# A change to a kernel

A Trainium2 kernel in Tile. Each change is traced through the code before it is run; then its result is given, and at the end why.

## The inputs

From the reference program:

~~~python
D_MODEL = 1024
BATCH = 1
SEQ = 1024
DEPTH = 1
N_HEADS = 8
HEAD_DIM = 64
ATT_WIDTH = N_HEADS * HEAD_DIM
PATTERNS = ((128, 1), (512, 4), (2048, 16))
SSM_GROUPS = 16
SSM_GROUP_CH = 16
SSM_WIDTH = SSM_GROUPS * SSM_GROUP_CH
SSM_STATE = 64
D_FF = 2048
CONV_W = 3
IN_WIDTH = 3 * ATT_WIDTH + SSM_WIDTH + 2 * D_MODEL
EPS = 1e-6
NEG_INF = -1e30
kernel_name = "gated_dilated_attn_s5_hybrid_block"
_drawn_inputs = setup_inputs
def setup_inputs(seed: int = 0) -> dict:
    key = jax.random.key(seed)
    ks = jax.random.split(key, 32)
    f32 = jnp.float32
    L, D, G, N, C = DEPTH, D_MODEL, SSM_GROUPS, SSM_STATE, SSM_GROUP_CH
    nrm = lambda k, shape, sc: jax.random.normal(k, shape, f32) * sc
    inp = {}
    inp["x"] = nrm(ks[0], (BATCH, SEQ, D), 1.0)
    inp["c"] = nrm(ks[1], (BATCH, D), 1.0)
    inp["w_ada"] = nrm(ks[2], (L, D, 6 * D), 0.5 * D ** -0.5)
    inp["b_ada"] = nrm(ks[3], (L, 6 * D), 0.02)
    inp["g_mix"] = 1.0 + nrm(ks[4], (L, D), 0.02)
    inp["w_in"] = nrm(ks[5], (L, D, IN_WIDTH), D ** -0.5)
    inp["b_gate"] = nrm(ks[6], (L, 2 * D), 0.02)
    inp["a_re"] = -0.5 + nrm(ks[7], (L, G, N), 0.01)
    inp["a_im"] = jnp.pi * jnp.arange(N, dtype=f32)[None, None, :] + nrm(ks[8], (L, G, N), 0.01)
    inp["log_dt"] = jax.random.uniform(ks[9], (L, G), f32, math.log(1e-3), math.log(1e-1))
    inp["b_re"] = nrm(ks[10], (L, G, N, C), (2 * C) ** -0.5)
    inp["b_im"] = nrm(ks[11], (L, G, N, C), (2 * C) ** -0.5)
    inp["c_re"] = nrm(ks[12], (L, G, C, N), (2 * N) ** -0.5)
    inp["c_im"] = nrm(ks[13], (L, G, C, N), (2 * N) ** -0.5)
    inp["d_skip"] = nrm(ks[14], (L, SSM_WIDTH), 1.0)
    inp["w_glu"] = nrm(ks[15], (L, SSM_WIDTH, SSM_WIDTH), SSM_WIDTH ** -0.5)
    inp["b_glu"] = nrm(ks[16], (L, SSM_WIDTH), 0.02)
    inp["w_proj_att"] = nrm(ks[17], (L, ATT_WIDTH, D), ATT_WIDTH ** -0.5)
    inp["w_proj_ssm"] = nrm(ks[18], (L, SSM_WIDTH, D), SSM_WIDTH ** -0.5)
    inp["w_out"] = nrm(ks[19], (L, D, D), D ** -0.5)
    inp["g_ffn"] = 1.0 + nrm(ks[20], (L, D), 0.02)
    inp["w_up"] = nrm(ks[21], (L, D, 2 * D_FF), D ** -0.5)
    inp["w_conv"] = nrm(ks[22], (L, CONV_W, D_FF), CONV_W ** -0.5)
    inp["b_conv"] = nrm(ks[23], (L, D_FF), 0.02)
    inp["w_down"] = nrm(ks[24], (L, D_FF, D), D_FF ** -0.5)
    inp["g_final"] = 1.0 + nrm(ks[25], (D,), 0.02)
    return inp
def setup_inputs(seed=0):
    import zlib
    import numpy as np
    out = dict(_drawn_inputs(seed))
    spreads = {}
    factors = {'b_ada': 3.139,
     'g_mix': 8.0,
     'b_gate': 8.0,
     'a_re': 64.0,
     'a_im': 64.0,
     'log_dt': 64.0,
     'b_re': 64.0,
     'b_im': 64.0,
     'c_re': 64.0,
     'c_im': 64.0,
     'b_glu': 30.879,
     'g_ffn': 8.0,
     'b_conv': 23.106,
     'g_final': 7.808}
    for name, (base, spread) in spreads.items():
        noise = np.random.default_rng([zlib.crc32(name.encode()), seed]).standard_normal(out[name].shape)
        drawn = base * np.exp(spread * noise) if base else spread * noise
        out[name] = __import__('jax').numpy.asarray(drawn.astype(out[name].dtype))
    for name, factor in factors.items():
        out[name] = (out[name] * factor).astype(out[name].dtype)
    return out
~~~

## The kernel

This version passes the check below. Parts that the changes do not touch are left out, as marked.

~~~python
import math
from contextlib import ExitStack
import numpy as np
import concourse.bass as bass
import concourse.tile as tile
from concourse import mybir
from concourse.masks import make_identity
F32 = mybir.dt.float32
R32 = mybir.dt.float32r
AF = mybir.ActivationFunctionType
OP = mybir.AluOpType
PSUM = bass.MemoryType.PSUM
P = 128
D = 1024
S = 1024
KT = D // P
HF = 512
NH = 8
HD = 64
G = 16
NS = 64
C = 16
ND = KT // 2
T = 8
J = S // T
DFF = 2048
FT = DFF // P
NS4 = 4
GROWN = 1
# ... lines 30 to 37 stand in the diff
LOP = (4, 5, 6, 7)
# ... lines 39 to 53 stand in the diff
DOTS = ((5, 3), (5, 6), (6, 1), (6, 3), (7, 2), (7, 2), (7, 3), (7, 5))
POOL_DOTS = (4,)
STATS = ((7, 0),)
A2PACE, A2AHEAD, A2DELAY = 8.0, 2, 0.0
LEAD, FILL_PACE, SCORE_PACE = 9, 1.55, 1.2
SLOW_PACE, LAST_PACE, SLOW_END = 1.52, 0.5, 60
S5_LAG, S5_Y = 2.0, 2.0
C_BADA, C_GMIX, C_GFFN, C_GFIN, C_BGATE, C_BGLU, C_BCONV, C_WCONV = 0, 48, 56, 64, 72, 88, 90, 106
NCOL = 154
TWO_PI = 2.0 * math.pi
PI_1 = 6.28125
PI_2 = float(np.float32(np.round((TWO_PI - PI_1) * 2 ** 20) / 2 ** 20))
PI_3 = TWO_PI - PI_1 - PI_2
MAGIC = 1.5 * 2.0 ** 23
PI_IN = 3.1415925
class Weights:
    def __init__(self, b, items):
        self.b, self.items = b, items
        self.raw, self.done, self.nl, self.ns = {}, {}, 0, 0
        self.slow, self.pending, self.held, self.second = False, None, {}, 0
        self.wide = self.limit = len(items)
    def _load_to(self, n):
        b = self.b
        while self.nl < min(n, self.limit):
            ap, cols = self.items[self.nl]
            second = self.nl % 2 == 1 and self.nl >= self.second
            if self.held.get(second, -1) >= self.ns:
                break
# ... lines 82 to 89 left out
    def _split_to(self, n):
        b, nc = self.b, self.b.nc
        while self.ns < min(n, len(self.items)):
            self.finish()
            self._load_to(self.ns + 1)
            cols = self.items[self.ns][1]
            raw = self.raw.pop(self.ns)
            if self.ns >= self.small and ((self.ns - self.small) % 3 == 0 or self.wide + 2 <= self.ns < self.wide + 4 or
                                          self.ns >= len(self.items) - 2):
                w = b.A([P, 2, 1024], R32, "whA")
            else:
                w = b.whl.tile([P, 2, 1024], R32, name="whl", tag="whl")
# ... lines 102 to 109 left out
    def _parts(self, w, raw, cols, lo, step, n):
        nc = self.b.nc
        for c in range(0, cols, step):
            cs = slice(c, c + step)
# ... lines 114 to 118 left out
    def finish(self):
        if self.pending is not None:
            self.b.drain(self.pending)
            for _ in self.pending:
# ... lines 123 to 131 left out
class Builder:
    def __init__(self, tc, I, O):
        self.tc, self.nc, self.I, self.O = tc, tc.nc, I, O
        self.clock = 0.0
        self.bg = []
    def unit(self, us):
        self.clock += us
        for t in list(self.bg):
# ... lines 140 to 144 left out
    def spawn(self, gen, delay=0.0):
        self.bg.append([gen, self.clock + delay])
    def drain(self, *gens):
        for t in list(self.bg):
            if not gens or t[0] in gens:
                for _ in t[0]:
# ... lines 151 to 167 left out
    def group(self, ps, w, kt, X, hf, c0=0):
# ... lines 169 to 173 left out
    def part(self, ps, w, x, cs):
        for k in range(KT // 2):
            xh, xl = x(k)
            ws = slice(k * P, (k + 1) * P)
# ... lines 178 to 182 left out
def body(tc, I, O, dbg=None):
    b = Builder(tc, I, O)
    nc = tc.nc
    with ExitStack() as ctx:
        ctx.enter_context(tc.manual_schedule())
        cst = ctx.enter_context(tc.tile_pool(name="cst", bufs=1))
        b.whl = ctx.enter_context(tc.tile_pool(name="whl", bufs=2))
# ... lines 190 to 201 left out
        KL = [pkl.tile([P, 2, S], R32, name=f"KL{i}") for i in range(2)]
# ... lines 203 to 208 left out
        xs = [b.B([P, S], F32, "xk") if k < 6 else pg1.tile([P, S], F32, name=f"x{k}") for k in range(KT)]
        spar = cst.tile([P, 3, G], F32, name="spar")
        items = []
        for p in range(1, 4):
            items += [(I["wq"][p], 1024), (I["wk"][p], 1024)]
        items += [(I["wus"][1], 1024)]
        i_att = len(items) + 5
        att_order = "g0 g1 g2 p0 p1 p2 g3 p3 g4 p4 g5 p5 g6 p6 g7 p7".split()
        for it in att_order:
            m = int(it[1])
            items += [(I["wga"][m], 1024) if it[0] == "g" else (I["wpa"][m], 512)]
        i_mrg = len(items)
        merge_order = "g0 g1 g2 glu g3 g4 p0 g5 p2 g6 p4 g7 p6".split()
        for it in merge_order:
            items += [(I["wglu"], 512) if it == "glu" else (I["wgs"][int(it[1])], 1024) if it[0] == "g" else
                      (I["wps"][int(it[1]) // 2], 512)]
        i_out = len(items)
        items += [(I["wout"][m], 1024) for _ in range(2) for m in range(KT)]
        i_up = len(items)
        items += [(I["wup"][j], 1024) for j in (0, FT // 2, FT, FT + FT // 2)]
        W = Weights(b, items)
# ... lines 230 to 244 left out
        for _ in range(WARM):
            nc.tensor.matmul(wps[:, :P], b.nones, b.nones, start=True, stop=True)
        halves = [slice(0, HF), slice(HF, S)]
        rr = pg1.tile([P, S], F32, name="rr")
        rows, raws = {}, {}
        def load_row(j):
            if j % 2 == 0:
                page = b.A([P, 2, D], F32, "ada")
                rows[j], rows[j + 1] = page[:, 0], page[:, 1]
            nc.sync.dma_start(rows[j], I["wada"][j * P:(j + 1) * P])
        def load_w(i):
            t = b.raw.tile([P, 1024], F32, name="wraw", tag="wraw") if i % 2 else \
                pg1.tile([P, 1024], F32, name="wvx", tag="wvx")
            src = I["w0"][i] if i < 4 else I["wv"][i - 4]
            for cs in halves if i == 0 else [slice(0, 1024)]:
                nc.sync.dma_start(t[:, cs], src[:, cs])
            raws[i] = t
        def split_w(i):
            raw = raws.pop(i)
            w = b.whl.tile([P, 2, 1024], R32, name="whl", tag="whl") if i in (0, 1, 5) else b.A([P, 2, 1024], R32, "whA")
            for cs in halves if i == 0 else [slice(0, 1024)]:
                nc.scalar.activation(w[:, 0, cs], raw[:, cs], AF.Copy)
                nc.gpsimd.tensor_sub(w[:, 1, cs], raw[:, cs], w[:, 0, cs].bitcast(F32))
                if i == 0:
                    xg_hi(0, [halves[1]] if cs.start == 0 else [])
            return w
        def xg_hi(k, parts):
            if k not in xg:
                xg[k] = b.A([P, 2, S], R32, "xg")
# ... lines 274 to 292 left out
        sqp = b.A([P, 2, S], F32, "sq")
        b0 = {k: b.ps(tag) for k, tag in zip(((1, 0), (2, 0), (0, 0), (3, 0), (1, 1), (2, 1), (0, 1)),
                                             ("s", "s", "t", "t", "mm", "mm", "o"))}
        w0, xg = [], {}
        def prep_a(k):
            row_dot(KT + k)
            nc.vector.tensor_scalar(gs1[:, k:k + 1], mod[:, KT + k:KT + k + 1], 1.0, cols[:, C_GMIX + k:C_GMIX + k + 1],
                                    op0=OP.add, op1=OP.mult)
            if k == 0:
                xg_hi(0, halves[:1])
            if k % 2 == 0:
                w0.append(split_w(k // 2))
            if k:
                xg_hi(k, [slice(0, S)])
# ... lines 307 to 310 left out
        def prep_b(k):
            for hs in halves if k == 0 else [slice(0, S)]:
                nc.vector.scalar_tensor_tensor(xg[k][:, 1, hs], xs[k][:, hs], gs1[:, k:k + 1],
                                               xg[k][:, 0, hs].bitcast(F32), op0=OP.mult, op1=OP.subtract)
        newton = {}
        def stats(h2):
            sps = b.ps("o")
            nc.tensor.matmul(sps, b.nones, sqp[:, 0, halves[h2]], start=True, stop=True)
            newton[h2] = rsqrt_of(b, rr[:, halves[h2]], sps)
            next(newton[h2])
        late = {}
        for fn, at in ((row_dot, DOTS), (stats, STATS)):
            for a, kn in enumerate(at):
                late.setdefault(kn, []).insert(0, (fn, a))
# ... lines 325 to 328 left out
        for k in range(KT):
# ... lines 330 to 333 left out
            elif k < 7:
# ... lines 335 to 340 left out
            elif k == 6:
# ... lines 342 to 344 left out
            for n, ((t, hf), ps) in enumerate(b0.items()):
                w = w0[k // 2][:, :, o + t * P:o + (t + 1) * P]
                for fn, a in late.get((k, n), []):
                    fn(a)
                b.mm3(ps, w[:, 0], w[:, 1], xg[k][:, 0, halves[hf]], xg[k][:, 1, halves[hf]], k == 0, k == KT - 1)
# ... lines 350 to 354 left out
        for e in range(2):
            page = b.A([P, 4, HF], F32, "t0")
            for j in range(4):
                t0[2 * e + j // 2, j % 2] = page[:, j]
        del page
        def scale_r(*ii):
            for i in ii:
                nc.vector.tensor_mul(t0[i], b0.pop(i), rr[:, halves[i[1]]])
        def u_a(k, hf):
            hs = halves[hf]
            mod_a(nc, u[k][:, 0, hs], xs[k][:, hs], xs[k][:, hs], gs1[:, k:k + 1], rr[:, hs], mod[:, k:k + 1])
        def u_b(k, hf):
            hs = halves[hf]
# ... lines 368 to 378 left out
        list(newton[0])
# ... lines 380 to 387 left out
        u.append(b.A([P, 2, S], R32, "u"))
        u_half(0, 0, (1, 0))
        u.append(b.A([P, 2, S], R32, "u"))
# ... lines 391 to 403 left out
        def add_bias0(t, hf):
            x = t0.pop((t, hf))
            nc.gpsimd.tensor_scalar(x, x, 1.0, bias0[:, t:t + 1], op0=OP.mult, op1=OP.add)
# ... lines 407 to 410 left out
        def put_v(t):
            if not V:
                V.extend(b.A([P, 8, 2, P], R32, "V") for _ in range(4))
            src = vps[t].rearrange("p (h d) -> p h d", h=8)
            for p in range(4):
                nc.scalar.activation(V[p][:, t, :, 0:HD], src[:, 2 * p:2 * p + 2], AF.Copy)
            yield
            for p in range(4):
                nc.vector.tensor_sub(V[p][:, t, :, HD:P], src[:, 2 * p:2 * p + 2], V[p][:, t, :, 0:HD].bitcast(F32))
        def qk_tiles(p):
            qs = b.A([P, 2, S], R32, "QS")
            kh = b.A([P, 2, S], R32, "KH")
            QK[p] = (qs, kh, KL[p % 2])
        def put_q(p, hf, ps):
            qs, hs = QK[p][0], halves[hf]
# ... lines 426 to 428 left out
            nc.vector.scalar_tensor_tensor(qs[64:128, 0, hs], ps[0:64], -0.125, qs[0:64, 0, hs].bitcast(F32),
                                           op0=OP.mult, op1=OP.subtract)
            yield 1.3
            nc.vector.scalar_tensor_tensor(qs[0:64, 1, hs], ps[64:128], -0.125, qs[64:128, 1, hs].bitcast(F32),
                                           op0=OP.mult, op1=OP.subtract)
        def put_k(p, hf, ps):
            (_, kh, kl), hs = QK[p], halves[hf]
# ... lines 436 to 452 left out
        for hf in range(2):
            for k in range(KT):
                if hf == 0:
                    if k % 2 == 0 and k < 6:
                        wv.append(split_w(5 + k // 2))
                        if k == 0:
                            load_w(7)
                    if 1 < k + 1 < KT:
                        u.append(b.A([P, 2, S], R32, "u"))
# ... lines 462 to 464 left out
                    if k == 2:
                        list(newton[1])
# ... lines 467 to 471 left out
                else:
# ... lines 473 to 481 left out
                    list(put)
# ... lines 483 to 505 left out
        for t in range(4, 8):
            list(put_v(t))
        for x in us0:
            put_us(*x)
        t0.clear()
# ... lines 511 to 514 left out
        def gen_qk(p):
            i = iw + 2 * (p - 1)
            qk_tiles(p)
            for j, put in enumerate((put_q, put_k)):
# ... lines 519 to 541 left out
        def gen_3a():
            for n, it in enumerate(att_order):
# ... lines 544 to 548 left out
                if it[0] == "g" and m % 2 == 0:
                    Tm.append(b.A([P, 2, S], F32, "Tm"))
                tm = Tm[m // 2][:, m % 2]
                for hf in range(2):
                    hs = slice(hf * HF, (hf + 1) * HF)
# ... lines 554 to 590 left out
        def load_h(m):
            ht = b.B([P, S], F32, "h") if m < 6 else b.E([P, S], F32, "h")
            nc.sync.dma_start(ht, I["xT"][m])
            h.append(ht)
        merged, sgs = [], {}
        def gate_ssm(m, wg):
            if m % 2 == 0:
                page = b.A([P, 2, S], F32, "sg")
                sgs[m], sgs[m + 1] = page[:, 0], page[:, 1]
# ... lines 600 to 607 left out
        lows = []
        def proj_ssm(m, wp, c0):
            mt = b.A([P, 2, S], R32, "merged")
            merged.append(mt)
            sig = sgs.pop(m)
            for hf in range(2):
                hs = slice(hf * HF, (hf + 1) * HF)
# ... lines 615 to 622 left out
                else:
                    for fn in lows:
                        fn()
                    lows[:] = [lambda mt=mt, t=t, hs=hs: nc.vector.tensor_sub(mt[:, 1, hs], t, mt[:, 0, hs].bitcast(F32))]
        def gen_ada():
            order = list(range(16, 24)) + list(range(32, 40))
            ld = []
            for n in range(len(order) + 2):
                if n < len(order):
                    ld.append(b.B([P, D], F32, "adaB"))
# ... lines 633 to 639 left out
        def gen_ada2(j0, pace, ahead):
            page = b.A([P, 2, D], F32, "cpage")
            load_c(b, page[:, 0])
            ld = []
            def load():
                ld.append(b.A([P, 2, D], F32, "ada2"))
# ... lines 646 to 652 left out
            c2 = silu_of(b, page)
# ... lines 654 to 660 left out
        for n, it in enumerate(merge_order):
# ... lines 662 to 674 left out
            elif it[0] == "g":
# ... lines 676 to 688 left out
        for fn in lows:
            fn()
        add_bias(16, 24)
        add_bias(32, 40)
        nc.vector.scalar_tensor_tensor(gs2, mod[:, 32:40], 1.0, cols[:, C_GFFN:C_GFFN + KT], op0=OP.add, op1=OP.mult)
        p3.close()
        zs.clear()
        u.clear()
        Tm.clear()
# ... lines 698 to 706 left out
        rawx = ctx.enter_context(tc.tile_pool(name="rawx", bufs=1))
        acc = b.E([P, S], F32, "acc2")
        X, ops, diff = {}, {}, {}
        def op_new(name):
            ops[name] = [b.A([P, 2, 2, HF], R32, "op") for _ in range(2)]
# ... lines 712 to 714 left out
        def op_hi(name, k, src):
            nc.scalar.activation(op(name)(k)[0], src, AF.Copy)
        def op_lo(name, k, src, eng):
            hi, lo = op(name)(k)
            eng.tensor_sub(lo, src, hi.bitcast(F32))
        hd = [b.dram.tile([P, S], F32, name=f"hd{k}") for k in range(KT)]
# ... lines 721 to 725 left out
        def residual(src, x, m, gate, hs, first, last):
            nc.vector.scalar_tensor_tensor(x, src, mod[:, gate + m:gate + m + 1], x, op0=OP.mult, op1=OP.add)
# ... lines 728 to 732 left out
            if last:
                ends.setdefault(hs.start, []).append(sq)
            else:
                (nc.vector if gate == 40 and m % ND >= LATE_ACC else nc.gpsimd).tensor_add(acc[:, hs], sq, acc[:, hs])
        def norm2(n, hf, tiles, low):
            hs = halves[hf]
            if n < KT:
                nc.vector.scalar_tensor_tensor(tiles[n][2], h[n][:, hs], gs2[:, n:n + 1], acc[:, hs],
                                               op0=OP.mult, op1=OP.mult)
# ... lines 742 to 745 left out
            if n >= LAG2:
                op_lo(*tiles[n - LAG2], nc.gpsimd if n - LAG2 in low else nc.vector)
        def gen_u2a():
            hs = halves[0]
# ... lines 750 to 758 left out
        def gen_u2b():
            v = nc.vector
            hs = halves[1]
# ... lines 762 to 774 left out
            op_new("T2")
            for k in range(4):
# ... lines 777 to 780 left out
                op_hi("T2", k, x22[k])
                op_lo("T2", k, x22[k], nc.gpsimd)
                yield T2P
            diff.update(T1=x11, T3=x12, T4=x21)
# ... lines 785 to 787 left out
                op_hi(name, k, diff[name][k])
        def more_lo(name):
            for k in range(4):
                op_lo(name, k, diff[name][k], nc.vector)
        def gen_ada1(j0, pace):
            page = b.A([P, 2, D], F32, "ada1")
            load_c(b, page[:, 0])
            yield 6.0
            nc.scalar.activation(page[:, 0], page[:, 0], AF.Silu)
            for j in range(j0, j0 + 8):
                nc.sync.dma_start(page[:, 1], I["wada"][j * P:(j + 1) * P])
                yield pace
                ada_dot(nc, mod, j, page[:, 1], page[:, 0])
            add_bias(j0, j0 + 8)
        for hf in range(2):
            for m in range(KT):
                i = i_out + hf * KT + m
                w = W.get(i)
                W.prefetch(i + 3)
                if hf == 0 and m + 2 < KT:
                    load_h(m + 2)
                ps = b.ps("mm" if m % 2 else "s")
                b.run(b.group(ps, w, KT, M, hf))
                residual(ps, h[m][:, halves[hf]], m, 16, halves[hf], m == 0, m == KT - 1)
            if hf == 0:
                b.drain(ga2)
            b.spawn(gen_u2b() if hf else gen_u2a(), U2B if hf else U2A)
# ... lines 815 to 830 stand in the diff
                for j in (1, 2):
                    nc.vector.scalar_tensor_tensor(c[:, :j], edge[:, e, 2 - j:], wc[j], c[:, :j], op0=OP.mult, op1=OP.add)
            def act(c):
                lag.append(lambda: nc.scalar.activation(c, c, AF.Silu))
# ... lines 835 to 851 stand in the diff
            if r == KT - 1:
                return
            yield 3.0 if r else SPY
            yield from sums(r, f4)
        def late_sums(r):
            f4 = b.A([P, 4, HF], F32, "f")
            nc.sync.dma_start(f4, fq[r // NS4][0][:, :, r % NS4])
            yield 6.0
            yield from sums(r, f4)
        def sums(r, f4):
            x11, x12, x21, x22 = [f4[:, i] for i in range(4)]
            for o, x, y in ((x11, x12, x11), (x12, x22, x12), (x22, x22, x11), (x21, x21, x22)):
                nc.vector.tensor_sub(o, x, y)
                yield 1.5
            nc.sync.dma_start(fq[r // NS4][1][:, :, r % NS4], f4)
        NU, NB = FT - 2, FT - 2 + ND
        NP = NB + ND
        start = lambda n: 7 * n - 2 * max(n - NB, 0)
        raws, half, scr, sw = {}, {}, {}, {}
        count = [0]
        def source(n, e):
            if n < NU:
                return I["wup"][n % 2 * FT + 1 + n // 2 + e * FT // 2]
            return I["wdn"][(n - NU) % ND + e * ND][:, (n - NU) // ND * 1024:][:, :1024]
        def raw_tile(i):
            pool, tag = ((b.raw, "wraw"), (b.raw2, "wraw2"), (rawx, "wraw3"), (rawx, "wraw4"))[i]
            return pool.tile([P, 1024], F32, name=tag, tag=tag)
        def load_pair(n):
            raws[n] = [raw_tile(n % 2 * 2 + e) for e in range(2)]
            for e in range(2):
                nc.sync.dma_start(raws[n][e], source(n, e))
        def load_one(n):
            raws[n] = [raw_tile(n - NU)]
            nc.sync.dma_start(raws[n][0], source(n, 0))
        def add(n, name):
            a11, a12, a21, a22 = [raws[n][e][:, q * HF:(q + 1) * HF] for e in range(2) for q in range(2)]
            v = nc.vector
            if n not in scr:
                scr[n] = b.whl.tile([P, 4, HF], F32, name="scr", tag="whl")
            if name == "s2":
                v.tensor_add(scr[n][:, 0], a21, a22)
                v.tensor_sub(scr[n][:, 1], scr[n][:, 0], a11)
            elif name == "s3":
                v.tensor_sub(scr[n][:, 2], a11, a21)
            elif name == "s4":
                v.tensor_sub(scr[n][:, 3], a12, scr[n][:, 1])
        def prep(n, name):
            if name[0] == "a":
                src = raws[n][int(name[1]) - 1][:, int(name[2]) * HF - HF:int(name[2]) * HF]
            else:
                src = scr[n][:, int(name[1]) - 1]
            if n >= NB and name in ("s1", "s4"):
                if n not in sw:
                    sw[n] = b.A([P, 2, 2, HF], R32, "sw")
                w = sw[n][:, int(name == "s4")]
            else:
# ... lines 908 to 924 stand in the diff
        at(-8, load_pair, 1)
        for t, name in zip(MORE, ("T3", "T1", "T4")):
# ... lines 927 to 946 stand in the diff
        ws = [W.get(i_up), W.get(i_up + 1)]
        page[0] = b.A([P, 2, S], F32, "f")
        W.prefetch(i_up + 4)
        def ops2(q):
            lo, hi = op(f"1{q + 1}"), op(f"2{q + 1}")
            return lambda k, hf: lo(k) if k < KT // 2 else hi(k - KT // 2)
        for hf in range(2):
            for kind in range(2):
                if hf == 0 and kind:
                    ws += [W.get(i_up + 2), W.get(i_up + 3)]
                for e in range(2):
                    j = 2 * kind + e
                    if hf:
                        tick(2 * j - 8)
                    ps = b.ps("mm" if e else "s")
                    b.run(b.group(ps, ws[j], KT, ops2(hf), hf))
                    settle()
                    block(0, kind, e, hf, ps)
        b.spawn(spill(0, page.pop(0)), SP0)
        X.clear()
        del ops["12"]
        del ws
        ft = {}
        def load_q(name, blk):
            i = ("11", "12", "21", "22", "T1", "T3", "T4", "T2").index(name)
            ft[name] = b.A([P, NS4, HF], F32, "ft")
            nc.sync.dma_start(ft[name], fq[blk][i // 4][:, i % 4])
        def hi_q(name):
            op_new(name)
            for k in range(NS4):
                op_hi(name, k, ft[name][:, k])
        def lo_q(name, blk):
            for k in range(NS4):
                op_lo(name, k, ft[name][:, k], nc.vector)
            del ft[name]
        hp = {}
        def load_hp(n):
            if n % 2:
                pg = b.A([P, 2, S], F32, "hp")
                hp[n] = [pg[:, 0], pg[:, 1]]
            else:
                hp[n] = [b.E([P, S], F32, "h") for _ in range(2)]
            for e in range(2):
                nc.sync.dma_start(hp[n][e], hd[n + e * ND])
        def store_hp(n):
            for e in range(2):
                nc.sync.dma_start(hd[n + e * ND], hp[n][e])
        hv = {}
        def load_hh(n, hf):
            pg = (b.E if n < 2 and hf == 0 else b.B)([P, 2, HF], F32, "hh")
            for e in range(2):
# ... lines 998 to 1005 stand in the diff
                at(p + qh, hi_q, o)
                at(p + qh + 1, lo_q, o, blk)
        at(14, lambda: b.spawn(gen_ada1(40, ADA1)))
        at(mid + 2 * ND + 2, lambda: b.spawn(late_sums(KT - 1)))
        for j in range(ND):
            at(mid + 2 * ND + 5 * j - 2, load_hp, j)
            at(mid + 2 * ND + 5 * (j + 1) + STORE, store_hp, j)
            at(start(NB + j) - 2, load_hh, j, 0)
            at(start(NP) + j - 3, load_hh, j, 1)
            for e in range(2):
                at(max(start(NP) + GROWN * j + GROW, start(NB + j) + 5), lambda j=j, e=e: grow(nc.gpsimd if e in GPOOL else nc.vector, NB + j, e, ts[NB + j][e]))
        def finish(n, e, hf, c, hs=None):
            if n < NU:
                block(1 + n // 2, n % 2, e, hf, c)
                return
            j = (n - NU) % ND
            m = j + e * ND
            if n < NB:
                x = hp[j][e][:, halves[hf]]
                nc.vector.scalar_tensor_tensor(x, c, mod[:, 40 + m:41 + m], x, op0=OP.mult, op1=OP.add)
                return
            hs = hs or halves[hf]
            x = hv[m, hf][:, hs.start - hf * HF:hs.stop - hf * HF]
            last = j == ND - 1 and (hf == 1 or e == 1)
            residual(c, x, m, 40, hs, j == 0 and e == hf, last)
            if not last:
                nc.scalar.activation(x, x, AF.Copy, scale=cols[:, C_GFIN + m:C_GFIN + m + 1])
            elif e != hf:
                b.spawn(final(b, hv, hf, acc, ends, hs, cols, O), PD if hf else FIN)
        def grow(eng, n, e, c, cs=slice(0, HF)):
# ... lines 1036 to 1052 stand in the diff
            w, x = half[n, a] if keep else half.pop((n, a)), op(o)
            for k in range(KT // 2):
                xh, xl = x(k)
                ws = slice(k * P, (k + 1) * P)
                mm = lambda wp, xp, i: nc.tensor.matmul(ps, w[:, wp, ws], xp[:, cs], start=first and k + i == 0,
                                                        stop=k == KT // 2 - 1 and i == 2, skip_group_check=not first)
                for i, (wp, xp) in enumerate(((0, xh), (0, xl), (1, xh))):
                    mm(wp, xp, i)
                b.unit(0.68 * (cs.stop - cs.start) / HF)
        def copy_of(ps):
            t = b.tp()
            nc.scalar.activation(t, ps, AF.Copy)
            return t
        def seed(n, src):
            bank[n, "B"] = b.ps("s")
            nc.scalar.activation(bank[n, "B"], src, AF.Copy)
        for p, (n, name, hs) in enumerate(steps):
            tick(p)
            up, low, end = n < NU, NU <= n < NB, n >= NB
            if end and name in ("M5", "M3"):
                cs = slice(hs.start - HF, hs.stop - HF) if hs else slice(0, HF)
                ps = b.ps(("mm", "t")[p % 2])[:, :cs.stop - cs.start]
                product(n, name, ps, True, cs, hs is not None)
                if name == "M5":
                    grow(nc.vector, n, 0, ps, cs)
                    finish(n, 1, 1, ps, hs)
                else:
                    finish(n, 0, 1, ps, hs)
                continue
            if name == "M1":
# ... lines 1083 to 1091 stand in the diff
                    if n % 2 == 0:
                        store = b.whl.tile([P, 4, HF], F32, name="scr", tag="whl") if n == NB else b.A([P, 4, HF], F32, "ts")
                    ts[n] = [store[:, 2 * (n % 2) + i] for i in range(2)]
                if low:
                    nc.scalar.activation(ts[n][0], ps, AF.Copy)
                else:
                    seed(n, ps)
            elif name == "M2":
                if up and n % 2 == 0:
                    page[1 + n // 2] = b.A([P, 2, S], F32, "f")
                if low:
                    nc.scalar.activation(ts[n][1], ps, AF.Copy)
                else:
                    finish(n, 0, 0, ps)
                del bank[n, "A"]
            elif name == "M6":
                if end:
                    nc.scalar.activation(ts[n][0], ps, AF.Copy)
                else:
                    tmp[n, "U2"] = copy_of(ps)
                if low:
                    finish(n, 0, 0, ts[n][1])
            elif name == "M5":
                tmp[n, "M5"] = copy_of(ps)
                if n == 0:
                    c22 = b.ps("o")
                    nc.vector.tensor_add(c22, bank[n, "B"], tmp.pop((n, "M5")))
                    finish(n, 1, 1, c22)
            elif name == "M7":
                if end:
                    nc.scalar.activation(ts[n][1], ps, AF.Copy)
                elif n:
                    c22 = b.ps("o")
                    nc.vector.tensor_add(c22, ps, tmp.pop((n, "M5")))
                    finish(n, 1, 1, c22)
            elif name == "M4":
                finish(n, 1, 0, ps)
                del bank[n, "B"]
                if up and n % 2:
                    b.spawn(spill(1 + n // 2, page.pop(1 + n // 2)), 3.0)
            else:
                nc.vector.tensor_add(ps, ps, tmp.pop((n, "U2")))
# ... lines 1134 to 1140 stand in the diff
    rms_of(b, acc[:, hs], ends.pop(hs.start))
    yield 0.5
    cs = slice(hs.start - hf * HF, hs.stop - hf * HF)
    for m0 in (6, 0, 2, 4):
        out = b.A([P, 2, 256], F32, "out") if hf else None
        for m in (m0 + 1, m0):
            x = hv[m, hf][:, cs]
            o = out[:, m - m0] if hf else x
            if m == KT - 1 or hf and m == ND - 1:
                nc.vector.scalar_tensor_tensor(o, x, cols[:, C_GFIN + m:C_GFIN + m + 1], acc[:, hs], op0=OP.mult, op1=OP.mult)
            else:
                (nc.gpsimd if m in FPOOL[hf] else nc.vector).tensor_mul(o, x, acc[:, hs])
            if not hf:
                nc.sync.dma_start(O["outT"][m][:, hs], o)
                yield 0.5
        if hf:
            nc.sync.dma_start(O["outT"][m0:m0 + 2, :, hs].rearrange("m p s -> p m s"), out)
            yield 0.5
def rms_of(b, acc, ends):
    ps = b.ps("o")[:, :acc.shape[-1]]
    b.nc.tensor.matmul(ps, b.nones, acc, start=True, stop=False)
    for n, x in enumerate(ends):
        b.nc.tensor.matmul(ps, b.nones, x, start=False, stop=n == len(ends) - 1)
    list(rsqrt_of(b, acc, ps))
def rsqrt_of(b, r, ps):
    nc = b.nc
    nc.scalar.activation(r, ps, AF.Abs_reciprocal_sqrt, bias=b.epsc, scale=-1.0 / D)
    t = b.tp()[:, :r.shape[-1]]
    nc.scalar.activation(t, r, AF.Square, scale=math.sqrt(0.5 / D))
    yield
    nc.vector.scalar_tensor_tensor(t, ps, -EPS * D, t, op0=OP.add, op1=OP.mult)
    nc.vector.scalar_tensor_tensor(r, t, 1.5, r, op0=OP.add, op1=OP.mult)
def mod_a(nc, hi, x, t, gs, r, sh):
    nc.vector.scalar_tensor_tensor(t, x, gs, r, op0=OP.mult, op1=OP.mult)
    nc.scalar.activation(hi, t, AF.Identity, bias=sh)
def mod_b(nc, hi, lo, t, sh):
    nc.vector.scalar_tensor_tensor(lo, t, sh, hi.bitcast(F32), op0=OP.add, op1=OP.subtract)
# ... lines 1178 to 1180 left out
def silu_of(b, page):
    b.nc.scalar.activation(page[:, 1], page[:, 0], AF.Sigmoid)
    b.nc.vector.tensor_mul(page[:, 1], page[:, 1], page[:, 0])
    return page[:, 1]
def ada_dot(nc, mod, j, a, csil):
    nc.vector.tensor_tensor_reduce(out=a, in0=a, in1=csil, op0=OP.mult, op1=OP.add, scale=1.0, scalar=0.0,
# ... lines 1187 to 1195 left out
def s5_coefficients(nc, spar, pw, ff, AA, sc):
# ... lines 1197 to 1205 left out
    v.tensor_scalar(kk, ang, 1.0 / TWO_PI, MAGIC, op0=OP.mult, op1=OP.add)
    v.tensor_scalar(kk, kk, -MAGIC, None, op0=OP.add)
    v.scalar_tensor_tensor(rr, kk, -PI_1, ang, op0=OP.mult, op1=OP.add)
    v.scalar_tensor_tensor(rr, kk, -PI_2, rr, op0=OP.mult, op1=OP.add)
    v.scalar_tensor_tensor(rr, kk, -PI_3, rr, op0=OP.mult, op1=OP.add)
    v.tensor_scalar(rr, rr, PI_IN, -PI_IN, op0=OP.min, op1=OP.max)
# ... lines 1212 to 1215 left out
    v.tensor_scalar(cn, t0, -2.0, 1.0, op0=OP.mult, op1=OP.add)
# ... lines 1217 to 1220 left out
    v.tensor_scalar(nr, pw[:, 0, 1], -1.0, None, op0=OP.add)
# ... lines 1222 to 1246 left out
    v.tensor_scalar(AA[64:P, 1], AA[64:P, 1], -1.0, None, op0=OP.mult)
def attention(b, V, QK, Oat, pS, near, far, ident, mcol, fill):
# ... lines 1249 to 1256 left out
    def score(step, job, e, c):
        p, h2, j = job
        i = 2 * j + e
        if e == 0 and c == 0:
# ... lines 1261 to 1266 left out
            st[job] = pS.tile([P, (4 * j + 3) * P], F32, name=f"S{j}", tag=f"S{j}")
# ... lines 1268 to 1275 left out
        qsl = slice(i * P, (i + 1) * P)
# ... lines 1277 to 1279 left out
        nc.vector.tensor_tensor_reduce(out=tl[:, k0:k1], in0=ps[:, :ch[c]],
# ... lines 1281 to 1283 left out
                                       op0=OP.add, op1=OP.min, scale=1.0, scalar=3e38, accum_out=mc[:, c:c + 1])
        if c == len(ch) - 1:
            if c == 1:
                nc.vector.tensor_tensor(mc[:, 0:1], mc[:, 0:1], mc[:, 1:2], op=OP.min)
            def soft():
                nc.scalar.activation(tl, tl, AF.Exp, bias=mc[:, 0:1], scale=-1.0, accum_out=mc[:, 2:3])
            def norm():
                nc.vector.reciprocal(mc[:, 3:4], mc[:, 2:3])
                nc.gpsimd.tensor_scalar(tl, tl, mc[:, 3:4], 0.0, op0=OP.mult, op1=OP.add)
            later.setdefault(step + 1, []).append(soft)
            later.setdefault(step + 2, []).append(norm)
# ... lines 1295 to 1298 left out
    def transpose(step, g):
# ... lines 1300 to 1305 left out
        src = [2 * jj * P, o1 + 2 * jj * P]
        src += [o1 + (2 * jj + 1) * P] if last else [(2 * jj + 1) * P, o1 + (2 * jj + 1) * P]
        for n, o in enumerate(src):
            nc.tensor.transpose(tps[:, n * P:(n + 1) * P], sl[:, o:o + P], ident)
        w = len(src) * P
# ... lines 1311 to 1315 left out
    def pv(g):
# ... lines 1317 to 1330 left out
        if last:
            if h2 == 0 and j == 0:
                Oat.append(b.A([P, 2, S], R32, "Oat"))
            t = b.tp()
            hp = slice(64 * h2, 64 * h2 + 64)
# ... lines 1336 to 1345 left out
    for g in range(-lead, nb):
        for fn in later.pop(g, []):
            fn()
# ... lines 1349 to 1372 left out
class S5:
    def __init__(self, b, I, pw, ff, AA, ident, usd, pool, zs, cols):
        self.b, self.I, self.pw, self.ff, self.AA, self.ident, self.usd = b, I, pw, ff, AA, ident, usd
        self.pool, self.zs, self.cols = pool, zs, cols
        self.z, self.yd = {}, {}
    def chain(self, coeff):
        b, nc, I = self.b, self.b.nc, self.I
# ... lines 1380 to 1387 left out
        top, low = slice(0, 64), slice(64, P)
        for rows, x in ((top, bc[0:64, 2:4]), (low, bc[64:P, 1:3])):
            v.tensor_scalar(x, x, -1.0, None, op0=OP.mult)
# ... lines 1391 to 1405 left out
        U8 = [b.B([P, 8, J], F32, "U8") for _ in range(2)]
        def load_u8():
            for q in range(2):
                for t in range(T):
                    src = self.usd[q][:, t].rearrange("(g c) j -> c g j", c=C)
                    bl = T - 1 - t
                    nc.scalar.dma_start(U8[q][bl * C:(bl + 1) * C], src)
# ... lines 1413 to 1416 left out
        tt = b.C([P, S], F32, "tt")
# ... lines 1418 to 1459 left out
        L, TP = {}, {}
        def matrices(q):
            yield from end_states(q)
            yield from toeplitz(q)
            ready.add(q)
        sweep = [(l, (2 << l) - 1, J // (2 << l)) for l in range(7)]
        sweep += [(l, (3 << l) - 1, J // (2 << l) - 1) for l in range(5, -1, -1)]
        def scan(q):
            gs = slice(8 * q, 8 * q + 8)
            for l, j0, cnt in sweep:
                d = 1 << l
                dst = L[q][:, :, j0::2 * d][:, :, :cnt]
                src = L[q][:, :, j0 - d::2 * d][:, :, :cnt]
                ta = tt[:, :8 * cnt].rearrange("p (g j) -> p g j", g=8)
                tb = tt[:, HF:HF + 8 * cnt].rearrange("p (g j) -> p g j", g=8)
                v.tensor_mul(ta, src, AA[:, 0, l, gs, None].to_broadcast([P, 8, cnt]))
                for rows, other in ((top, low), (low, top)):
                    v.tensor_mul(tb[rows], src[other], AA[other, 1, l, gs, None].to_broadcast([64, 8, cnt]))
# ... lines 1478 to 1496 left out
        for q in range(2):
            gs = slice(8 * q, 8 * q + 8)
# ... lines 1499 to 1516 left out
    def gelu(self, q):
# ... lines 1518 to 1528 left out
        w = b.B([P, S], F32, "gw")
        v.tensor_mul(w, ybf, ybf)
        v.tensor_scalar(w, w, 0.044715, 1.0, op0=OP.mult, op1=OP.add)
# ... lines 1532 to 1534 left out
        zh = b.B([P, S], R32, "zh")
        zl = b.B([P, S], R32, "zl")
# ... lines 1537 to 1541 left out
    def glu(self, w):
        b, nc = self.b, self.b.nc
        X = lambda k, hf: (self.z[k][1][:, hf * HF:(hf + 1) * HF], self.z[k][2][:, hf * HF:(hf + 1) * HF])
        for m in range(2):
            pg = b.B if m == 0 else b.C
            oh = pg([P, S], R32, "zsh")
            ol = pg([P, S], R32, "zsl")
            for hf in range(2):
# ... lines 1550 to 1553 left out
                s3 = sg.rearrange("p (j t) -> p j t", t=T)
                nc.vector.tensor_mul(s3, s3, self.z[m][0].rearrange("p t j -> p j t")[:, hf * 64:(hf + 1) * 64])
                hs = slice(hf * HF, (hf + 1) * HF)
# ... lines 1557 to 1564 left out
def bias_table():
    p = np.arange(P)[:, None]
    d = p - np.arange(S)[None] + (S - P)
    mult = (d <= 128).astype(np.int64) + ((d % 4 == 0) & (d <= 512)) + ((d % 16 == 0) & (d <= 2048))
    ok = (d >= 0) & (mult > 0)
    lm = np.log(np.maximum(mult, 1).astype(np.float64))
    out = np.empty((NH, P, S), np.float32)
# ... lines 1572 to 1574 left out
def layout(x, c, w_ada, b_ada, g_mix, w_in, b_gate, a_re, a_im, log_dt, b_re, b_im, c_re, c_im, d_skip,
           w_glu, b_glu, w_proj_att, w_proj_ssm, w_out, g_ffn, w_up, w_conv, b_conv, w_down, g_final):
    A = np.ascontiguousarray
    a = {}
    a["xT"] = A(x[0].T).reshape(KT, P, S)
# ... lines 1580 to 1609 left out
def kernel(**inputs):
    import concourse.bacc as bacc
    from concourse.bass_utils import run_bass_kernel_spmd
    arrays = layout(**{k: np.asarray(v) for k, v in inputs.items()})
    nc = bacc.Bacc("TRN2", target_bir_lowering=False, num_devices=1, dynamic_dma_scratch_size=1024)
    I = {k: nc.dram_tensor("in_" + k, v.shape, mybir.dt.from_np(v.dtype), kind="ExternalInput").ap()
         for k, v in arrays.items()}
    O = {"outT": nc.dram_tensor("outT", (KT, P, S), F32, kind="ExternalOutput").ap()}
# ... lines 1618 to 1620 left out
    r = run_bass_kernel_spmd(nc, [{"in_" + k: v for k, v in arrays.items()}], core_ids=[0])
    return np.ascontiguousarray(r.results[0]["outT"].reshape(D, S).T)[None]
~~~

## The check

Each version is built for the chip and then run in the instruction-level simulator with its race detector on. The run must end, and the outputs must be finite and agree with the reference within bounds. A version can fail by a data race, a semaphore race, a deadlock, NaN or inf, wrong values, a read of memory that it has not written, or a refusal by the build. The simulator fills memory that was never written with NaN and refuses most reads of bytes that still belong to an earlier tile. Tile gives a tile its slot at its first write; tiles of one tag take their slots in the order in which the code first writes them, while other ready work may be reordered; a deadlock over slots is found when the kernel is built.

## Change 1, to the kernel above

~~~diff
--- before.py
+++ after.py
@@ -30,8 +30,7 @@
 GROW, GPOOL, PD = -2, (), 2.8
 FPOOL = ((0, 2, 6), (0, 2, 6))
 STORE = 2
-SP0, SPY = 3.0, 12.0
-AT2 = (-4, -4, -3, -3, 0, -2, -1)
+SP0, SPY = 3.0, 17.0
 U2P, T2P = 1.3, 2.6
 U2N = 2
 LAG2 = 2
@@ -39,15 +38,12 @@
 U2A, U2B = 7.5, 3.0
 ADA1 = 8.0
 FIN, LATE_ACC = 5.0, 3
-ORD = ("a11", "s1", "s2", "a12", "s3", "s4", "a22")
-AT = (-4, -3, -3, -2, -1, 0, 1)
+PREP = 4
 ORD0 = ("a11", "s2", "a12", "s3", "s1", "s4", "a22")
 AT0 = (-7, -7, -5, -5, -3, -3, 0)
-ORD2 = ("a11", "s2", "a12", "s3", "a22", "s1", "s4")
 MORE = (0, 1, 2)
 QLOAD = ((-7, -7, -4, -3, -1, 1, 3), (-9, -8, -4, -2, 10, 0, 15))
 QHI = ((-5, -3, 0, 2, 3, 5, 6), (-7, -5, -2, 0, 12, 2, 17))
-AT1 = (-4, -3, -2, -1, 0)
 EPS = 1e-6
 BIG = 1e30
 WARM = 26
@@ -815,16 +811,20 @@
         edge = cst.tile([P, 2, 2], F32, name="edge")
         page = {}
         fq = [[b.dram.tile([P, 4, NS4, HF], F32, name=f"fq{j}{i}") for i in range(2)] for j in range(2)]
-        lag = []
-        def settle():
-            for fn in lag:
-                fn()
-            lag.clear()
+        lag, older, lows, shifted = [], [], [], []
+        def settle(*lists):
+            for fns in lists or (older, lag):
+                for fn in fns:
+                    fn()
+                fns.clear()
         def block(r, kind, e, hf, src):
             m = r + e * FT // 2
             c = page[r][:, e, halves[hf]]
             if kind == 1:
-                nc.vector.tensor_mul(c, src, c)
+                if r:
+                    shifted.append(lambda: nc.vector.tensor_mul(c, src, c))
+                else:
+                    nc.vector.tensor_mul(c, src, c)
                 return
             wc = [cols[:, C_WCONV + j * FT + m:C_WCONV + j * FT + m + 1] for j in range(3)]
             def late(c):
@@ -835,17 +835,22 @@
             nc.scalar.activation(c, src, AF.Identity, bias=cols[:, C_BCONV + m:C_BCONV + m + 1], scale=wc[0])
             if hf == 0:
                 nc.scalar.activation(edge[:, e], src[:, HF - 2:HF], AF.Copy)
-            for j in (1, 2):
-                nc.vector.scalar_tensor_tensor(c[:, j:], src[:, :HF - j], wc[j], c[:, j:], op0=OP.mult, op1=OP.add)
-            if hf == 0:
-                act(c)
-                if e == 1 and r > 0:
-                    c = page[r][:, e, halves[1]]
+            other = page[r][:, e, halves[1]]
+            def shifts():
+                for j in (1, 2):
+                    nc.vector.scalar_tensor_tensor(c[:, j:], src[:, :HF - j], wc[j], c[:, j:], op0=OP.mult, op1=OP.add)
+                if hf == 0:
+                    act(c)
+                    if e == 1 and r > 0:
+                        late(other)
+                        act(other)
+                elif e == 0 or r == 0:
                     late(c)
                     act(c)
-            elif e == 0 or r == 0:
-                late(c)
-                act(c)
+            if r:
+                shifted.append(shifts)
+            else:
+                shifts()
         def spill(r, f):
             f4 = f.rearrange("p e (h s) -> p (e h) s", h=2)
             nc.sync.dma_start(fq[r // NS4][0][:, :, r % NS4], f4)
@@ -908,17 +913,41 @@
                 w = (b.B if count[0] % 8 < 6 or n >= NU - 1 else b.E)([P, 2, HF], R32, "half")
                 count[0] += 1
             nc.scalar.activation(w[:, 0], src, AF.Copy)
-            nc.vector.tensor_sub(w[:, 1], src, w[:, 0].bitcast(F32))
+            lows.append(lambda: nc.vector.tensor_sub(w[:, 1], src, w[:, 0].bitcast(F32)))
             half[n, name] = w
         early = {}
         def at(p, fn, *a):
             early.setdefault(p, []).append((fn, a))
-        def pair_at(n, p, names, when, sums, more=True):
+        prods = {"M1": ("a11", "11"), "M2": ("a12", "21"), "M6": ("s2", "T2"), "M7": ("s3", "T3"), "M5": ("s1", "T1"),
+                 "M4": ("a22", "T4"), "M3": ("s4", "22")}
+        pieces = [slice(HF, HF + 256), slice(HF + 256, S)]
+        steps = [(0, name, None) for name in ("M1", "M6", "M2", "M7", "M5", "M3", "M4")]
+        steps += [(n, name, None) for n in range(1, NU) for name in ("M1", "M5", "M6", "M2", "M7", "M3", "M4")]
+        steps += [(NU + j, name, None) for i in (0, 2) for name in ("M1", "M2") for j in (i, i + 1)]
+        steps += [(n, name, None) for n in range(NU, NB) for name in ("M6", "M5", "M7", "M3", "M4")]
+        steps += [(NB + j, name, None) for j, name in
+                  ((0, "M1"), (1, "M1"), (0, "M6"), (0, "M2"), (0, "M7"), (1, "M6"), (0, "M4"), (1, "M2"), (2, "M1"), (1, "M7"),
+                   (2, "M6"), (1, "M4"), (2, "M2"), (3, "M1"), (2, "M7"), (3, "M6"), (2, "M4"), (3, "M2"), (3, "M7"))]
+        steps += [(NB, "M5", None), (NP - 1, "M4", None), (NB, "M3", None)]
+        steps += [(n, name, None) for n in range(NB + 1, NP - 1) for name in ("M5", "M3")]
+        steps += [(NP - 1, name, hs) for hs in pieces for name in ("M5", "M3")]
+        pos = {(n, name): p for p, (n, name, _) in reversed(list(enumerate(steps)))}
+        def pair_at(n, p, sums, more=True):
             for name in ("s2", "s3", "s4"):
                 at(p + sums, add, n, name)
-            for name, t in zip(names, when):
-                at(p + t, prep, n, name)
-            free = max(p + t for name, t in zip(names, when) if name[0] == "a")
+            free = 0
+            for m, (name, _) in prods.items():
+                if NU <= n < NB and m in ("M1", "M2"):
+                    continue
+                if n == 0:
+                    t = AT0[ORD0.index(name)]
+                elif n >= NB and m in ("M5", "M3"):
+                    t = p - 2 + (m == "M3")
+                else:
+                    t = min(pos[n, m] - PREP, p - 1) if n >= NB and name[0] == "s" else pos[n, m] - PREP
+                if name[0] == "a":
+                    free = max(free, t + 1)
+                at(t, prep, n, name)
             if more and n + 2 < NP:
                 at(free, load_pair, n + 2)
         at(-8, load_pair, 0)
@@ -927,20 +956,23 @@
             at(t, more_hi, name)
             at(t + 1, more_lo, name)
         for n in range(NU):
-            pair_at(n, 7 * n, ORD if n else ORD0, AT if n else AT0, -5 if n else -7, n < NU - 2)
+            pair_at(n, 7 * n, -5 if n else -7, n < NU - 2)
         mid = 7 * NU
         for j in range(ND):
-            at(mid - 7 + 1 if j > 1 else mid - 14 + 1, load_one, NU + j)
-            for name in ("a11", "a12"):
-                at(mid + 2 * j - 3, prep, NU + j, name)
-        at(mid - 1, load_pair, NU)
-        at(mid + 3, load_pair, NU + 1)
+            at(mid - 7 + 3 if j > 1 else mid - 14 + 3, load_one, NU + j)
+            for m in ("M1", "M2"):
+                at(pos[NU + j, m] - PREP, prep, NU + j, prods[m][0])
+        at(mid, load_pair, NU)
+        at(mid + 4, load_pair, NU + 1)
         for j in range(ND):
-            pair_at(NU + j, mid + 2 * ND + 5 * j, ("s2", "s1", "s3", "s4", "a22"), AT1, -5)
+            pair_at(NU + j, mid + 2 * ND + 5 * j, -5)
         for n in range(NB, NP):
-            pair_at(n, start(n), ORD2, AT2, -5)
+            pair_at(n, start(n), -5)
         def tick(p):
-            settle()
+            settle(lows, older)
+            older.extend(lag)
+            lag.clear()
+            settle(shifted)
             for q in sorted(k for k in early if k <= p):
                 for fn, a in early.pop(q):
                     fn(*a)
@@ -998,8 +1030,6 @@
                 m = n + e * ND
                 nc.sync.dma_start(pg[:, e], hd[m][:, halves[hf]])
                 hv[m, hf] = pg[:, e]
-        prods = {"M1": ("a11", "11"), "M2": ("a12", "21"), "M6": ("s2", "T2"), "M7": ("s3", "T3"), "M5": ("s1", "T1"),
-                 "M4": ("a22", "T4"), "M3": ("s4", "22")}
         for blk, p in ((0, mid), (1, start(NB))):
             for ql, qh, o in zip(QLOAD[blk], QHI[blk], ("11", "21", "T2", "T3", "T1", "T4", "22")):
                 early.setdefault(p + ql, []).insert(0, (load_q, (o, blk)))
@@ -1036,17 +1066,6 @@
             m = n - NB + e * ND
             x = hv[m, 1][:, cs]
             eng.scalar_tensor_tensor(x, c, mod[:, 40 + m:41 + m], x, op0=OP.mult, op1=OP.add)
-        pieces = [slice(HF, HF + 256), slice(HF + 256, S)]
-        steps = [(0, name, None) for name in ("M1", "M6", "M2", "M7", "M5", "M3", "M4")]
-        steps += [(n, name, None) for n in range(1, NU) for name in ("M1", "M5", "M6", "M2", "M7", "M3", "M4")]
-        steps += [(NU + j, name, None) for i in (0, 2) for name in ("M1", "M2") for j in (i, i + 1)]
-        steps += [(n, name, None) for n in range(NU, NB) for name in ("M6", "M5", "M7", "M3", "M4")]
-        steps += [(NB + j, name, None) for j, name in
-                  ((0, "M1"), (1, "M1"), (0, "M6"), (0, "M2"), (0, "M7"), (1, "M6"), (0, "M4"), (1, "M2"), (2, "M1"), (1, "M7"),
-                   (2, "M6"), (1, "M4"), (2, "M2"), (3, "M1"), (2, "M7"), (3, "M6"), (2, "M4"), (3, "M2"), (3, "M7"))]
-        steps += [(NB, "M5", None), (NP - 1, "M4", None), (NB, "M3", None)]
-        steps += [(n, name, None) for n in range(NB + 1, NP - 1) for name in ("M5", "M3")]
-        steps += [(NP - 1, name, hs) for hs in pieces for name in ("M5", "M3")]
         ts, bank, tmp = {}, {}, {}
         def product(n, name, ps, first, cs=slice(0, HF), keep=False):
             a, o = prods[name]
@@ -1083,9 +1102,9 @@
                 bank[n, "A"] = b.ps("mm")
             elif name == "M5":
                 bank[n, "D"] = b.ps("t")
-            elif name == "M6" and low:
-                seed(n, ts[n][0])
             ps = bank[n, {"M1": "A", "M2": "A", "M5": "D", "M3": "D"}.get(name, "B")]
+            if p + 1 < len(steps) and steps[p + 1][1] == "M6" and NU <= steps[p + 1][0] < NB:
+                seed(steps[p + 1][0], ts[steps[p + 1][0]][0])
             product(n, name, ps, name in ("M1", "M5"))
             if name == "M1":
                 if not up:
@@ -1134,7 +1153,8 @@
                 finish(n, 0, 1, ps)
                 del bank[n, "D"]
             ps = None
-        assert not early
+        settle(lows, shifted)
+        assert not early and not lag and not older
         b.drain()
 def final(b, hv, hf, acc, ends, hs, cols, O):
     nc = b.nc
~~~

### Trace

1. Hunks in order.
 - Constants: `SPY` goes 12 to 17; `AT`, `AT1`, `AT2`, `ORD`, `ORD2` go; `PREP = 4` arrives.
 - `settle(*lists)` works on four Python lists: `lag`, `older`, `lows`, `shifted`.
 - `block` defers its DVE shifts and multiplies for r > 0. Touched: PSUM `src`, page "f", `edge`.
 - `prep` defers the low half. Touched: tiles "half", "sw", "wraw*", and whl (`scr`).
 - `steps`, `prods` and `pieces` move up; `pos` and `pair_at` compute prep times; `load_one` and `load_pair` move.
 - `tick` settles in a new order.
 - The low-phase `seed` moves one step earlier (PSUM tag "s").
 - The closing asserts change.

2. Names. `prods`, `steps` and `pos` need NU, NB, NP and ND, bound earlier at `NU, NB = FT - 2, FT - 2 + ND`: 14, 18, NP = 22. Rebinding `lows` hits the name that `proj_ssm` uses, but its last contents were run at `for fn in lows: fn()` before `p3.close()`. Lambdas in `prep`, `block` and `shifts` capture per-call locals, so no late-binding error exists.

3. Positions: n = 0 holds 0–6; n = 1..13 starts at 7n with M1 M5 M6 M2 M7 M3 M4; M1/M2 of 14..17 hold 98–105; 106–125 hold five steps each; the end holds 126–155. `pos` is built reversed, so (21,"M5") is 152, its first piece.

4. Does a product read a low half not yet written? Prep at tick t writes `w[:, 0]`; the low half comes at the next tick's `settle(lows, older)`, before that step's product. Every lead for n ≥ 1 is at least 4. For n = 0, a11 is prepped at -7 and read at 0; s1 at -3 and read at 4; a22 at 0 and read at 6. Preps run in `tick(-2)` are settled in `tick(0)` ahead of product 0. Each low half is written before its reader.

5. Can a reload take a raw slot before the deferred subtraction reads it? For n = 5: a22 preps at 37, its low lands at 38, and `free` = 38 issues `load_pair(7)`, after the settle in that tick. `load_one` 14 and 15 at 87: a22 of 12 is prepped at 84+6-4 = 86, low at 87 first. `load_one` 16 and 17 at 94: a22 of 13 at 93. `load_pair(14)` at 98 reuses wraw and wraw2, whose last prep is a12 of 15 at 97. `load_pair(15)` at 102 reuses the other two, last prepped at 101. At the end: 18's a22 at 128, load of 20 at 129; 19's at 133, load of 21 at 134. Always exactly one tick, and lows go first.

6. Are loads early enough? Sums of 14, 15, 16, 17 run at 101, 106, 111, 116, against loads at 98, 102, 107, 112. 18: load 117, sums 121. 19: load 122, a11 123, sums 126. 20: load 129, a11 130, sums 131. 21: load 134, a11 135, sums 136. `raws[14]` is rebound at 98 after a12 of 14 at 96. No prep precedes its data.

7. `scr` shares two whl slots with the end `store`, which is first written at M6 of 18, step 128. 18's s3 and s4 prep at 125, lows at 126, so store at 128 can take that slot. `scr[20]` at 131 needs 19's slot: s3 and s4 at 130, lows at 131, settled before `add`. `scr[21]` at 136: 20's at 135, lows at 136. In the up phase n's last s prep is 7n+1 and n+2 adds at 7n+9. The tight cases rest on `settle(lows, older)` leading `tick`.

8. "half" slots. From n = 13 on only B is used. A lead of 4 keeps five live. In the end phase, tick 125 has a22 of 17, a11 of 18 and 19, and s2, a12, s3 of 18: six. Ticks 130 and 135 also give six. The earlier schedule at tick 123 held s3, s4, a22 of 17 plus four of 18: seven. Hence the six are no more than the earlier schedule held. The "sw" times, p-2 and p-1, are unchanged.

9. Deferred shifts: is `src` overwritten or released first? M2 ends bank A, M3 ends D, M4 ends B, and c22 is its own "o" tile, so no matmul follows in those tiles. Shifts come at the next tick; the next "mm" allocation is at 7n+7 against A's shifts at 7n+4. B's shifts at tick 7n+7 precede the next seed after M1. No allocation waits on a later instruction.

10. Convolution order. e = 0: M2 at 7n+3 writes `edge`, M3's shifts with `late(c)` run at 7n+6. e = 1: hf 1 shifts at 7n+5; hf 0 is M4 at 7n+6, its shifts and `late(other)` at 7n+7. Acts appended there go to `older` at 7n+8 and run at 7n+9. The kind 1 multiply of n+1 is earliest at tick 7n+11. So Silu precedes the multiply, and `edge` is rewritten only by n+2.

11. Does `spill` read the page before the deferred last multiply? It is spawned at M4 with delay 3.0 and steps only as the clock advances in a product; the next step's `tick` first runs `settle(shifted)`. For n = 13, M4 is 97 and tick 98 flushes. Closed. For r = 0 nothing is shifted; `settle()` before each block flushes both act lists.

12. SPY 17: row 0's page finishes near clock 3+17+6 plus granularity, about step 10 at 2.72 per product. The next "f" after page 1 is step 17, and `gen_ada1` spawns at 14. Room remains.

13. Seed moved: at 110, `seed(15, ...)` allocates "s" while bank[14,"B"] is live. Two "s" tiles at once already occur at 127–132 (18 and 19), so two slots exist. `ts[15][0]` was written at 99, `ts[14][0]` at 98 before the seed at 105. Accumulation without start needs set written-bits: the Trainium skill says ScalarE writes leave them alone, and the printed "s" groups write all 512 columns, so bits stay set.

14. Closing: the last early keys are at most 149, `lag` last fills from n = 12, so the asserts hold; no late lows remain after 142.

15. Weighing: no fault found. The riskiest new access is the deferred subtraction reading raw or `scr` bytes in the very tick their slot is refilled; `settle(lows, older)` at the head of `tick` closes it. Hidden lines of `b.A`, `b.B` and `b.ps` leave a small residue. The forecast is a pass.

Verdict before the run: it passes the check (chance of passing: 88 in 100).

### Result

The version passed the check. It also gave the right result on a Trainium2 chip.

## Why change 1 passed

A near version deadlocked:

~~~text
DeadlockException: Deadlock detected!
Tile wraw4_9061 (needed by I-9063, InstDMACopy from kernel.py::887) is waiting for a slot of tag 'wraw4' (without tag= or offset=, a tile's tag is its name) of pool 'rawx' (bufs=1); all of that tag's slots are held by wraw4_8773.
Tile scr_9001 (needed by I-9002, InstTensorTensor from kernel.py::897) is waiting for a slot of tag 'whl' of pool 'whl' (bufs=2); all of that tag's slots are held by scr_8875, scr_8899.
If the tiles on a line above must be live at the same time, raise bufs= for their tag or give some of them another tag.
  line 1638, in kernel: with tile.TileContext(nc) as tc:
~~~

From that version to this one:

~~~diff
--- before.py
+++ after.py
@@ -945,5 +945,5 @@
                     t = p - 2 + (m == "M3")
                 else:
-                    t = pos[n, m] - PREP
+                    t = min(pos[n, m] - PREP, p - 1) if n >= NB and name[0] == "s" else pos[n, m] - PREP
                 if name[0] == "a":
                     free = max(free, t + 1)
~~~

The tightest place is the two-slot `whl` tag in the end phase. `store` for `n == NB` takes one slot at its first write (step 128) and keeps it until the `grow` calls at 144 and 145. `scr[19]`, `scr[20]` and `scr[21]` therefore pass through the other.

`pair_at` first writes `scr[20]` at tick 131. Here `s3` of 19 is prepped at `min(pos[n, m] - PREP, p - 1)` = min(131, 130) = 130. Its deferred `tensor_sub` and that of `s4` right after it, the last readers of `scr[19]`, are issued by `settle(lows, older)` at the head of tick 131, ahead of `add`. The same holds for `scr[21]` at 136.

In the near version that prep falls at 131. Its subtraction waits in `lows` until tick 132, behind the `tensor_add` that needs the slot. The message fits: `scr_9001`, wanted by an `InstTensorTensor`, waits on `scr_8875` and `scr_8899`, likely `scr[19]` and `store`. The `wraw4_9061` line is likely a consequence: `load_pair(21)` needs pair 19's slot, whose remaining readers come after the blocked add.

The deciding rule comes from the check's text and the code: a slot is given at first write, in written order, so where all of the tag's other slots are held and both are on one engine whose order `manual_schedule` fixes, as here on DVE, the last reader must be issued before the next tile's first write.

The trace in hindsight. Step 7 decided it: `s3` and `s4` of 19 at 130, lows at 131 before `add`; it has the right ticks without quoting the `min` that yields 130.

Step 14 is false in "no late lows remain after 142": `a22` of 21 is prepped at 146 - 4 = 142, so its low is issued at tick 143, still before its product at 146.

Step 8's room for the "half" tiles was inferred from the old schedule, and step 13's two "s" slots from a later overlap; the pool sizes are left out. The build shows that neither deadlocks, and the run that the moved `seed` gives right values, also on the chip.

To carry over. When a change defers the last read of a rotating tile to the next tick, list for each slot the tick of that deferred read and the tick of the next tile's first write, and check that the read is issued first where both fall in one tick.
